# A change to a kernel

A Trainium2 kernel in Tile. Each change is traced through the code before it is run; then its result is given, and at the end why.

## The inputs

From the reference program:

~~~python
D_MODEL = 1024
BATCH = 1
SEQ = 256
DEPTH = 4
GRID_W = 64
CTX_LEN = 256
N_MIXERS = 3
EPS = 1e-6
N_HEADS = 16
QK_NOPE = 64
QK_ROPE = 32
V_DIM = 64
Q_LORA = 256
KV_LORA = 128
ROPE_THETA = 10000.0
Q_BLOCK = 128
CONV_W = 31
SHORT_W = 3
POS_EMB = 33
FILTER_FO = 64
DECAY_FAST = 0.3
DECAY_SLOW = 1.5
DECAY_TARGET = 1e-2
D_FF = 2816
FFN_CONV_W = 3
N_A = (DEPTH + 2) // 3
N_B = (DEPTH + 1) // 3
N_C = DEPTH // 3
kernel_name = 'hybrid_mla_conformer_hyena_dit'
F32 = jnp.float32
~~~

The reference program's inputs, by name, type and shape:

~~~text
x: float32 [1, 256, 1024]
c: float32 [1, 1024]
ctx: float32 [1, 256, 1024]
c_ctx: float32 [1024]
ada_w: float32 [4, 1024, 6144]
ada_b: float32 [4, 6144]
norm_mix: float32 [4, 1024]
norm_ffn: float32 [4, 1024]
mla_w_dq: float32 [2, 1024, 256]
mla_q_norm: float32 [2, 256]
mla_w_uq: float32 [2, 256, 1536]
mla_w_dkv: float32 [2, 1024, 160]
mla_kv_norm: float32 [2, 128]
mla_w_ukv: float32 [2, 128, 2048]
mla_qk_gain: float32 [2, 2, 96]
mla_w_o: float32 [2, 1024, 1024]
cf_w_pw1: float32 [1, 1024, 2048]
cf_b_pw1: float32 [1, 2048]
cf_w_dw: float32 [1, 31, 1024]
cf_b_dw: float32 [1, 1024]
cf_ln_g: float32 [1, 1024]
cf_ln_b: float32 [1, 1024]
cf_w_pw2: float32 [1, 1024, 1024]
cf_b_pw2: float32 [1, 1024]
hy_w_in: float32 [1, 1024, 3072]
hy_b_in: float32 [1, 3072]
hy_w_short: float32 [1, 3, 3072]
hy_b_short: float32 [1, 3072]
hy_f_w1: float32 [1, 33, 64]
hy_f_b1: float32 [1, 64]
hy_f_w2: float32 [1, 64, 64]
hy_f_b2: float32 [1, 64]
hy_f_w3: float32 [1, 64, 2048]
hy_sin_freq: float32 [1, 64]
hy_skip: float32 [1, 1024]
hy_w_out: float32 [1, 1024, 1024]
hy_b_out: float32 [1, 1024]
ffn_w_up: float32 [4, 1024, 5632]
ffn_w_dw: float32 [4, 3, 2816]
ffn_b_dw: float32 [4, 2816]
ffn_w_down: float32 [4, 2816, 1024]
~~~

## The kernel

This version passes the check below. Parts that the changes do not touch are left out, as marked.

~~~python
import math
from itertools import chain
from contextlib import ExitStack
import numpy as np
import concourse.bass as bass
import concourse.tile as tile
from concourse import mybir
from concourse._compat import with_exitstack
from concourse.masks import make_identity
F32 = mybir.dt.float32
F32R = mybir.dt.float32r
I32 = mybir.dt.int32
AF = mybir.ActivationFunctionType
ALU = mybir.AluOpType
AX = mybir.AxisListType
P = 128
D = 1024
KT = D // P
T = 512
L = 256
DEPTH = 4
D_FF = 2816
NP = D_FF // P
N_HEADS = 16
NOPE = 64
PE = 32
HD = NOPE + PE
HG = 4
NG = N_HEADS // HG
QL = 256
KVL = 128
CW = QL + KVL + PE
CONV_W = 31
CPAD = (CONV_W - 1) // 2
CGRP = ((0, 2), (2, 4), (4, 6), (6, 8))
CBLK = ((0, 113, 0, 98, 0), (83, 128, 98, 98, 15), (181, 75, 196, 60, 15))
EPS = 1e-6
SEED, SEED_A, SEED_B = 0x5F200000, 1.6819481, 0.70399369
GRID_W = 64
POS_EMB = 33
FO = 64
RAW = 4
WB = 10
GB = 37
STEPS = 24
GROUPS = ((0, 8), (8, 16), (16, 22))
MAGIC = 12582912.0
TWO_PI_HI = 6.28125
TWO_PI_LO = 2.0 * math.pi - TWO_PI_HI
def r(ap):
    return ap.bitcast(F32R)
def _columns():
    spec = [
        ("norm_mix", DEPTH * KT), ("norm_ffn", DEPTH * KT), ("ada_b", DEPTH * 48),
        ("q_norm", 4), ("kv_norm", 2), ("gcol", 4),
        ("cf_b1", 16), ("cf_g", KT), ("cf_b", KT), ("cf_b2", KT),
        ("hy_bin", 24), ("hy_w", 72), ("hy_bs", 24), ("hy_skip", KT), ("hy_bo", KT), ("hy_f", 3),
        ("ffn_w", DEPTH * NP * 3), ("ffn_b", DEPTH * NP),
    ]
    off, at = {}, 0
    for name, n in spec:
        off[name] = (at, n)
        at += n
    return off, at
COLS, NCOL = _columns()
@with_exitstack
def kernel_body(ctx: ExitStack, tc: tile.TileContext, xT, cT, cB, ada0, ada2, adaT1, adaT2, adaT3, prm, rows, rope, w_c, w_uq, w_ukv, w_o,
                         w_p1, w_p2, w_hi1, w_hi0, w_ho, w_fup, w_fd0, w_fd1, w_fd2, f_w12, f_w3, ztab, decay, dft, c_dft, c_w, c_k, c_b, out,
                         layers=(0, 1, 2, 3), final=True):
    nc = tc.nc
    const = ctx.enter_context(tc.tile_pool(name="const", bufs=1))
    main = ctx.enter_context(tc.tile_pool(name="main", bufs=1))
    wp = ctx.enter_context(tc.tile_pool(name="wp", bufs=3))
    gp = ctx.enter_context(tc.tile_pool(name="gp", bufs=GB))
    sp = ctx.enter_context(tc.tile_pool(name="sp", bufs=4))
    pm = ctx.enter_context(tc.tile_pool(name="pm", bufs=7, space=bass.MemoryType.PSUM))
    pa = ctx.enter_context(tc.tile_pool(name="pa", bufs=1, space=bass.MemoryType.PSUM))
    def ps_mm():
        return pm.tile([P, T], F32, tag="mm", name="mm")
    def ps_tr():
        return pm.tile([P, T], F32, tag="mm", name="tr")
    def g_tile():
        return gp.tile([P, T], F32, tag="g", name="g")
    def e_tile(shape=None):
        return gp.tile(shape or [P, T], F32, tag="g", name="e")
    ident = const.tile([P, P], F32, name="ident")
    make_identity(nc, ident)
    ones = const.tile([P, P], F32, name="ones")
    nc.gpsimd.memset(ones, 1.0)
    eps = const.tile([P, 1], F32, name="eps")
    nc.gpsimd.memset(eps, EPS)
    cs = const.tile([P, KT, 2], F32, name="cs")
    nc.sync.dma_start(out=cs, in_=cT)
    par = const.tile([P, NCOL], F32, name="par")
    nc.scalar.dma_start(out=par, in_=prm)
    rowt = const.tile([P, 2, 2, 2, PE], F32, name="rowt")
    nc.scalar.dma_start(out=rowt, in_=rows)
    ropet = const.tile([P, 2, 2, PE], F32, name="ropet")
    nc.scalar.dma_start(out=ropet, in_=rope)
    def col(name, *dims):
        o, n = COLS[name]
        return par[:, o:o + n]
    spad = const.tile([P, KT, 32], F32, name="spad")
    nc.gpsimd.memset(spad, 0.0)
    nc.scalar.activation(out=spad[:, :, 0:2], in_=cs, func=AF.Silu)
    x = main.tile([P, KT, T], F32, name="x")
    flip = [0]
    w_fdn = (w_fd0, w_fd1, w_fd2)
    def load_w(src, *sizes, act=True):
        raw = wp.tile([P, 2048], F32, tag="raw", name="raw", bufs=RAW)
        nc.sync.dma_start(out=raw[:, 0:sum(sizes)], in_=src)
        res, at = [], 0
        for n in sizes:
            hi = wp.tile([P, 1024], F32, tag="w", name="whi", bufs=WB)
            lo = wp.tile([P, 1024], F32, tag="w", name="wlo", bufs=WB)
            part = raw[:, at:at + n]
            flip[0] += 1
            if act or flip[0] % 2:
                nc.scalar.activation(out=r(hi[:, 0:n]), in_=part, func=AF.Copy)
            else:
                nc.vector.tensor_copy(out=r(hi[:, 0:n]), in_=part)
            nc.vector.tensor_tensor(out=r(lo[:, 0:n]), in0=part, in1=hi[:, 0:n], op=ALU.subtract)
            res.append((hi[:, 0:n], lo[:, 0:n]))
            at += n
        return res
    def load_pair(src, m=KT, act=True):
        return [both(t, lambda a: a.rearrange("p (k m) -> p k m", k=m)) for t in load_w(src, m * P, m * P, act=act)]
    def mm3(ps, a, b, start, stop):
        ah, al = a
        bh, bl = b
        nc.tensor.matmul(out=ps, lhsT=r(ah), rhs=r(bh), start=start, stop=False)
        nc.tensor.matmul(out=ps, lhsT=r(ah), rhs=r(bl), start=False, stop=False)
        nc.tensor.matmul(out=ps, lhsT=r(al), rhs=r(bh), start=False, stop=stop)
    def both(t, f):
        return f(t[0]), f(t[1])
    def stt(o, a, s, b, op0, op1, **kw):
        nc.vector.scalar_tensor_tensor(out=o, in0=a, scalar=s, in1=b, op0=op0, op1=op1, **kw)
    def split(hi, lo, src):
        nc.scalar.activation(out=r(hi), in_=src, func=AF.Copy)
        nc.vector.tensor_tensor(out=r(lo), in0=src, in1=hi, op=ALU.subtract)
    def rsqrt_seed(eng, v, n, tag):
        y = sp.tile([P, n], F32, tag=tag + "y", name="rsy", bufs=2)
        eng.tensor_scalar(out=y.bitcast(I32), in0=v.bitcast(I32), scalar1=-0.5, scalar2=SEED, op0=ALU.mult, op1=ALU.add)
        return y, sp.tile([P, n], F32, tag=tag + "u", name="rsu", bufs=2)
    def rsqrt(v, n, tag):
        y, u = rsqrt_seed(nc.vector, v, n, tag)
        t = sp.tile([P, n], F32, tag=tag + "t", name="rst", bufs=2)
        stt(u, v, -SEED_B, y, ALU.mult, ALU.mult)
        nc.vector.tensor_tensor(out=u, in0=u, in1=y, op=ALU.mult)
        stt(y, u, SEED_A, y, ALU.add, ALU.mult)
        nc.vector.tensor_tensor(out=u, in0=v, in1=y, op=ALU.mult)
        nc.vector.tensor_tensor(out=u, in0=u, in1=y, op=ALU.mult)
        nc.vector.tensor_scalar(out=t, in0=u, scalar1=0.375, scalar2=-1.25, op0=ALU.mult, op1=ALU.add)
        nc.vector.tensor_tensor(out=t, in0=t, in1=u, op=ALU.mult)
        stt(y, t, 1.875, y, ALU.add, ALU.mult)
        return y
    def rsqrt_side(v, n, tag):
        eng = nc.gpsimd
        y, u = rsqrt_seed(eng, v, n, tag)
        t = sp.tile([P, n], F32, tag=tag + "t", name="rst", bufs=2)
        for i in range(2):
            eng.tensor_tensor(out=u, in0=y, in1=y, op=ALU.mult)
            eng.tensor_tensor(out=u, in0=u, in1=v, op=ALU.mult)
            if i == 0:
                eng.tensor_scalar(out=t, in0=u, scalar1=-SEED_B, scalar2=SEED_A, op0=ALU.mult, op1=ALU.add)
            else:
                eng.tensor_scalar(out=t, in0=u, scalar1=0.375, scalar2=-1.25, op0=ALU.mult, op1=ALU.add)
                eng.tensor_tensor(out=t, in0=t, in1=u, op=ALU.mult)
                eng.tensor_scalar(out=t, in0=t, scalar1=1.875, scalar2=None, op0=ALU.add)
            eng.tensor_tensor(out=y, in0=y, in1=t, op=ALU.mult)
        return y
    def warm(func, after):
        t = sp.tile([P, 1], F32, tag="warm", name="warm", bufs=2)
        nc.scalar.activation(out=t, in_=after, func=func)
    mods = {}
    def mod_tile(li):
        if li not in mods:
            mods[li] = main.tile([P, 48, 2], F32, tag="mod", name="mod", bufs=2)
        return mods[li]
    def ada_group(li, g):
        mod_tile(li)
        ps = pa.tile([P, T], F32, tag="ada", name="ada")
        for k in range(KT):
            raw = wp.tile([P, 2048], F32, tag="raw", name="raw", bufs=RAW)
            nc.sync.dma_start(out=raw, in_=(ada0, None, ada2)[li][k * P:(k + 1) * P, g * 2048:(g + 1) * 2048])
            for c in range(4):
                nc.tensor.matmul(out=ps[32 * c:32 * c + 32, :], lhsT=spad[:, k, :], rhs=raw[:, c * T:(c + 1) * T],
                                 start=(k == 0), stop=(k == KT - 1))
            if k < KT - 1:
                yield
        sb = e_tile()
        nc.scalar.activation(out=sb, in_=ps, func=AF.Copy)
        late.append((li, g, sb))
        yield
    late = []
    def settle():
        if not late:
            return
        li, g, sb = late.pop()
        tr = ps_tr()
        for q in range(4):
            nc.tensor.transpose(out=tr[:, q * P:(q + 1) * P], in_=sb[:, q * P:(q + 1) * P], identity=ident)
        o = COLS["ada_b"][0] + li * 48 + g * 16
        nc.vector.tensor_tensor(
            out=mods[li][:, g * 16:(g + 1) * 16, :].rearrange("p (c q) s -> p q c s", c=4),
            in0=tr.rearrange("p (q c j) -> p q c j", q=4, c=4)[:, :, :, 0:2],
            in1=par[:, o:o + 16].rearrange("p (c q) -> p q c", c=4).unsqueeze(3).to_broadcast([P, 4, 4, 2]),
            op=ALU.add)
    asum = sp.tile([P, 48, 2, 2], F32, tag="asum", name="asum", bufs=1)
    def ada_side(li, src, o0):
        m = mod_tile(li)
        sb = [e_tile() for _ in range(4)]
        for i in range(4):
            nc.sync.dma_start(out=sb[i], in_=cB[:, i * T:(i + 1) * T])
            nc.scalar.activation(out=sb[i], in_=sb[i], func=AF.Silu)
        yield
        for u in range(o0 // 2, 24):
            raw = wp.tile([P, 2048], F32, tag="raw", name="raw", bufs=RAW)
            nc.sync.dma_start(out=raw, in_=src[u - o0 // 2])
            with tc.high_priority(offset=-100):
                for q in range(2):
                    for i in range(4):
                        t = e_tile()
                        nc.vector.tensor_tensor(out=t, in0=raw[:, q * D + (i % 2) * T:q * D + (i % 2 + 1) * T], in1=sb[i], op=ALU.mult)
                        nc.scalar.activation(out=t, in_=t, func=AF.Copy, accum_out=asum[:, 2 * u + q, i // 2, i % 2:i % 2 + 1])
            if u % 8 == 7:
                v = slice(2 * u - 14, 2 * u + 2)
                o = COLS["ada_b"][0] + li * 48 + 2 * u - 14
                nc.vector.tensor_tensor(out=m[:, v], in0=asum[:, v, :, 0], in1=asum[:, v, :, 1], op=ALU.add)
                nc.vector.tensor_tensor(out=m[:, v], in0=m[:, v], in1=par[:, o:o + 16].unsqueeze(2).to_broadcast([P, 16, 2]),
                                        op=ALU.add)
            yield
    filler = [iter(())]
    units = [0]
    spare = [iter(())]
    def fill(n=1):
        for _ in range(n):
            settle()
            if next(filler[0], 1) is None:
                units[0] += 1
    side = [iter(()), 0, 0, 0]
    def step():
        side[1] += 1
        if side[1] * side[3] // STEPS > side[2]:
            side[2] += 1
            next(side[0], None)
    def use(n):
        for _ in range(n):
            if next(spare[0], 1) is not None:
                fill()
    def need(n):
        while units[0] < n:
            was = units[0]
            fill()
            if units[0] == was:
                break
    class Sq:
        def __init__(self, c0):
            self.c0, self.acc, self.n, self.parts = c0, None, [0, 0], {}
# ... lines 260 to 272 left out
    HH = main.tile([P, KT, T], F32, name="hh")
    HL = main.tile([P, KT, T], F32, name="hl")
    class Norm:
        def __init__(self, li, which, sq):
            self.sq, self.li, self.c = sq, li, 24 * which
            self.g = col("norm_ffn" if which else "norm_mix")[:, li * KT:(li + 1) * KT]
            self.a = None
            self.y, self.R = {}, {}
        def sums(self, s, alone=False):
            ps = ps_tr()
            for t in range(2):
                for i, q in enumerate(self.sq.parts[s]):
                    nc.tensor.matmul(out=ps[:, t:t + 1], lhsT=q[:, s * L + t * P:s * L + (t + 1) * P], rhs=ones[:, 0:1],
                                     start=i == 0, stop=i == 1)
            v = sp.tile([P, 2], F32, tag="tv", name="tv")
            nc.scalar.activation(out=v, in_=ps[:, 0:2], func=AF.Identity, scale=1.0 / D, bias=eps)
            y = rsqrt(v, 2, "n") if alone else rsqrt_side(v, 2, "n")
            self.y[s] = e_tile()
            for t in range(2):
                nc.scalar.activation(out=self.y[s][:, t * P:(t + 1) * P], in_=ident, func=AF.Copy, scale=y[:, t:t + 1])
        def spread(self, s):
            self.R[s] = ps_mm()
            nc.tensor.matmul(out=self.R[s][:, s * L:(s + 1) * L], lhsT=ones, rhs=self.y[s][:, 0:L], start=True, stop=True)
        def apply(self, s):
            if s not in self.R:
                self.spread(s)
            R = self.R[s]
            v = slice(s * L, (s + 1) * L)
            self.m = mods[self.li]
            if self.a is None:
                self.a = sp.tile([P, KT, 2], F32, tag="moda", name="moda")
# ... lines 304 to 314 left out
    def update_x(li, which, o, ps, a, b, sq=None, bias=None):
        m = mods[li]
        src = ps
        if bias is not None:
            src = e_tile()
            nc.scalar.activation(out=src[:, a:b], in_=ps[:, a:b], func=AF.Identity, bias=bias)
        for s in range(a // L, b // L):
            v = slice(s * L, (s + 1) * L)
            stt(x[:, o, v], src[:, v], m[:, 24 * which + 16 + o, s:s + 1], x[:, o, v], ALU.mult, ALU.add)
        if sq is not None and b > sq.c0:
            sq.add(o, max(a, sq.c0), b)
    def unit(w, h, ps, a, b, at=None, during=None):
        n = w[0].shape[1]
        at = a if at is None else at
        for k in range(n):
            mm3(ps[:, at:at + b - a], both(w, lambda t: t[:, k, :]), both(h, lambda t: t[:, k, a:b]), k == 0, k == n - 1)
            if during is not None and k == during[0]:
                during[1]()
    def tail(get, h, upd, nxt, c0, after=None, mid=None):
# ... lines 334 to 379 left out
        def his(i, v):
            for k in range(KT):
                for q in range(2):
                    for wq in w[i][q]:
                        nc.tensor.matmul(out=banks[i][q][:, v], lhsT=r(wq[:, k, :]), rhs=r(HH[:, k, v]),
                                         start=k == 0 and wq is w[i][q][0], stop=False)
        def los(i, v):
            for k in range(KT):
                for q in range(2):
                    nc.tensor.matmul(out=banks[i][q][:, v], lhsT=r(w[i][q][0][:, k, :]), rhs=r(HL[:, k, v]),
                                     start=False, stop=k == KT - 1)
# ... lines 391 to 408 left out
    def proj_out(li, srcs, a, c0, sq, bias=None, mid=None):
        nxt = None
        if c0 == 0:
            need((24, 32, 32)[li])
            nxt = lambda: Norm(li, 1, sq)
        def upd(o, ps, p, q):
            update_x(li, 0, o, ps, p, q, sq, None if bias is None else bias[:, o:o + 1])
        return tail(lambda u, **kw: load_pair(srcs[u], **kw), a, upd, nxt, c0, fill, mid) or sq
    def two(ap):
        return ap.rearrange("p (s t) -> p s t", s=2)
    def ffn(li, nm):
# ... lines 420 to 432 left out
        G = {}
        def post(j, pg, pu):
            t = e_tile()
            nc.scalar.activation(out=t[:, c0:T], in_=pg[:, c0:T], func=AF.Identity, bias=bd[:, li, j:j + 1],
                                 scale=wd[:, li, j, 1:2])
            t2, p2 = two(t)[:, s0:2, :], two(pg)[:, s0:2, :]
            stt(t2[:, :, 1:L], p2[:, :, 0:L - 1], wd[:, li, j, 0:1], t2[:, :, 1:L], ALU.mult, ALU.add)
            stt(t2[:, :, 0:L - 1], p2[:, :, 1:L], wd[:, li, j, 2:3], t2[:, :, 0:L - 1], ALU.mult, ALU.add)
            nc.scalar.activation(out=t[:, c0:T], in_=t[:, c0:T], func=AF.Silu)
            nc.vector.tensor_tensor(out=t[:, c0:T], in0=t[:, c0:T], in1=pu[:, c0:T], op=ALU.mult)
            G[j] = (g_tile(), g_tile())
            split(G[j][0][:, c0:T], G[j][1][:, c0:T], t[:, c0:T])
        class Rows:
            def __init__(self, i, j0):
                self.i, self.j0 = i, j0
            def __getitem__(self, at):
                return G[self.j0 + at[1]][self.i][:, at[2]]
        nsq = Sq(0)
        def down(gi):
            j0, j1 = GROUPS[gi]
            end = gi == len(GROUPS) - 1
            def upd(o, ps, p, q):
                update_x(li, 1, o, ps, p, q, nsq if end and li != layers[-1] else None)
                if li == 3 and end:
                    nc.sync.dma_start(out=out[:, o, :], in_=x[:, o, L:T])
            nxt = (lambda: Norm(li + 1, 0, nsq)) if end and li != layers[-1] else None
            return tail(lambda u: load_pair(w_fdn[gi][li, u], j1 - j0), (Rows(0, j0), Rows(1, j0)), upd, nxt, c0, step)
        load = lambda j, **kw: load_pair(w_fup[li, j], **kw)
# ... lines 461 to 464 left out
        for j in range(NP):
            if j > 1:
# ... lines 467 to 472 left out
                if li == 1 and j == 3:
                    spare[0] = spectra_half(1, half_load(1, nc.sync))
                elif j % 2:
                    next(spare[0], None)
# ... lines 477 to 480 left out
    def mla(li, nm):
# ... lines 482 to 487 left out
        for u in range(2):
            w += [both(t, lambda a: a.rearrange("p (k c) -> p k c", k=2)) for t in load_w(w_c[j, u], 2 * CW, 2 * CW)]
        if li == layers[0]:
            spill()
        widths = ((0, QL), (QL, QL + KVL), (QL + KVL, CW))
# ... lines 493 to 495 left out
        def squeeze(s):
            ss = sp.tile([P, 6], F32, tag="css", name="css")
# ... lines 498 to 509 left out
        def turn(s):
            v = slice(s * L, (s + 1) * L)
            for i in ((2, 0, 1) if s or not qt else (2,)):
                tr = ps_tr()
                for t in range(2 * s, 2 * s + 2):
                    nc.tensor.transpose(out=tr[:, t * P:(t + 1) * P], in_=cn[t][:, i * P:(i + 1) * P], identity=ident)
                ch, cl = cT_[i]
                nc.scalar.activation(out=r(ch[:, v]), in_=tr[:, v], func=AF.Copy, scale=gains[i])
                stt(r(cl[:, v]), tr[:, v], gains[i], ch[:, v], ALU.mult, ALU.subtract)
# ... lines 519 to 541 left out
        def rope_into(mul, dst, src, w, t, nh):
# ... lines 543 to 545 left out
            sw = sp.tile([P, nh, PE], F32, tag="sw%d" % nh, name="sw", bufs=2)
# ... lines 547 to 556 left out
        def k_rope(t):
            rope_into(nc.vector.tensor_tensor, kp[:, t:t + 1, :], cn[t][:, QL + KVL:CW].unsqueeze(1), 1, t, 1)
        Oh, Ol = HH, HL
        gc = sp.tile([P, 2], F32, tag="gc", name="gc", bufs=1)
# ... lines 561 to 565 left out
        def project(g, t):
# ... lines 567 to 570 left out
            if t == 0:
                st = sp.tile([P, 4, 3 * HG], F32, tag="hst", name="hst", bufs=2)
                if qt:
                    nc.vector.memset(st[:, 0:qt, HG:3 * HG], 1.0)
                vt = wp.tile([P, 4, L], F32, tag="w", name="vt", bufs=WB)
# ... lines 576 to 600 left out
        def normalize(g, part):
# ... lines 602 to 609 left out
            for t in (2 * part, 2 * part + 1):
# ... lines 611 to 613 left out
                if t >= qt:
                    qv = qr[t][:, :, 0:NOPE]
                    mul(out=qv, in0=qv, in1=ry[:, t % 2, HG:2 * HG].unsqueeze(2).to_broadcast([P, HG, NOPE]), op=ALU.mult)
                    xr = sp.tile([P, HG, PE], F32, tag="xr", name="xr", bufs=2)
# ... lines 618 to 620 left out
        QK, PR = {}, {}
# ... lines 622 to 635 left out
        SC = {}
        def scores(n, part):
            Q, K = QK[n]
            if part == 0:
                SC[n] = ({}, sp.tile([P, 4], F32, tag="mx", name="mx"), sp.tile([P, 4], F32, tag="sm", name="sm"))
# ... lines 641 to 668 left out
        PT = {}
        todo = [(2, 0, 4), (2, 1, 4)] + ([(0, 0, 2)] if qt == 0 else [])
        def flip_p(n, i):
            t0, k2, ks = todo[i]
            prob = PR[n]
            tr = ps_tr()
            for kk in range(2):
                for t in range(2):
                    nc.tensor.transpose(out=tr[:, (2 * kk + t) * P:(2 * kk + t + 1) * P],
                                        in_=prob[t0 + t][:, (2 * k2 + kk) * P:(2 * k2 + kk + 1) * P], identity=ident)
            th = g_tile()
            nc.scalar.activation(out=th, in_=tr, func=AF.Copy)
            PT[n, i] = th
        OP = {}
# ... lines 683 to 699 left out
        def prepare(g, part):
            if g < NG:
                for t in (2 * part, 2 * part + 1):
                    project(g, t)
                normalize(g, part)
# ... lines 705 to 746 left out
    def conformer(li, nm):
        h = (HH, HL)
        b1 = col("cf_b1")
        raw = e_tile()
        nc.sync.dma_start(out=raw[:, 0:3 * P], in_=c_dft)
        dh, dl = g_tile(), g_tile()
        split(dh[:, 0:3 * P], dl[:, 0:3 * P], raw[:, 0:3 * P])
        brow = [e_tile(), e_tile()]
        KA = [[e_tile(), e_tile()] for _ in range(2)]
        for hc in range(2):
            nc.sync.dma_start(out=brow[hc], in_=c_b[:, hc * T:(hc + 1) * T])
            for i in range(2):
                nc.sync.dma_start(out=KA[hc][i], in_=ka_d[:, hc, i, :])
        blocks = [(s, b) for s in range(2) for b in range(3)]
        ng = len(CGRP)
        ysum = sp.tile([P, 6, ng], F32, tag="ysum", name="ysum", bufs=1)
        nc.gpsimd.memset(ysum, 0.0)
        vsum = sp.tile([P, 6, ng], F32, tag="yvar", name="yvar", bufs=1)
        nc.gpsimd.memset(vsum, 0.0)
        shift = sp.tile([P, 6], F32, tag="yshift", name="yshift", bufs=1)
        U, Y, VT, Z = [], {}, {}, {}
        nb = CBLK[1][3]
        def flip_in(g, s, b):
            c0, c1 = CGRP[g]
            w = (c1 - c0) * P
            t0, n = CBLK[b][0:2]
            ps = ps_tr()
            for c in range(c0, c1):
                nc.tensor.transpose(out=ps[0:n, (c - c0) * P:(c - c0 + 1) * P], in_=U[c][:, s * L + t0:s * L + t0 + n],
                                    identity=ident)
            vh, vl = duo(w)
            split(vh[0:n, 0:w], vl[0:n, 0:w], ps[0:n, 0:w])
            VT[g, s, b] = (vh[0:n, 0:w], vl[0:n, 0:w])
# ... lines 780 to 810 left out
        def layer_norm(s):
            v = slice(3 * s, 3 * s + 3)
            mean, d, var = [sp.tile([P, 3], F32, tag="ln%d" % i, name="ln%d" % i, bufs=2) for i in range(3)]
# ... lines 814 to 821 left out
            off = sp.tile([P, 3], F32, tag="lno", name="lno", bufs=2)
# ... lines 823 to 830 left out
        def conv(g, *todo):
            n = len(todo)
            for i in range(n + 2):
                for f, at in ((back, i - 2), (freq, i - 1), (flip_in, i)):
                    if 0 <= at < n:
                        for s, b in todo[at]:
                            f(g, s, b)
                yield
        def duo(w):
            if w == T:
                return g_tile(), g_tile()
            t = g_tile()
            return t[:, 0:w], t[:, w:2 * w]
        active = []
        def run():
            for c in list(active):
                if next(c, 1) is not None:
                    active.remove(c)
        def glu(o, pa_, pg, a, b):
            if o == len(U):
                U.append(e_tile())
            sg = U[o][:, a:b]
            nc.scalar.activation(out=sg, in_=pg, func=AF.Sigmoid, bias=b1[:, 8 + o:9 + o])
            stt(sg, pa_, b1[:, o:o + 1], sg, ALU.add, ALU.mult)
# ... lines 855 to 884 left out
        def turn(s):
            v_ = slice(s * L, (s + 1) * L)
            for o in range(KT):
                ps = ps_tr()
                for b in range(3):
                    o0, n = CBLK[b][2:4]
                    nc.tensor.transpose(out=ps[:, s * L + o0:s * L + o0 + n], in_=Y[o // 4, s, b][0:n, (o % 4) * P:(o % 4 + 1) * P],
                                        identity=ident[0:n, 0:n])
                v = e_tile()
                nc.scalar.activation(out=v[:, v_], in_=ps[:, v_], func=AF.Silu, scale=col("cf_g")[:, o:o + 1],
                                     bias=col("cf_b")[:, o:o + 1])
                split(HH[:, o, v_], HL[:, o, v_], v[:, v_])
        turn(0)
        return proj_out(li, w_p2, h, 0, Sq(0), bias=col("cf_b2"), mid=lambda: turn(1))
    def sin_layer(dst, ps, b, fr):
        t = e_tile()[0:FO, 0:L]
        m = e_tile()[0:FO, 0:L]
        nc.vector.tensor_scalar(out=t, in0=ps, scalar1=b, scalar2=fr, op0=ALU.add, op1=ALU.mult)
        nc.vector.tensor_scalar(out=m, in0=t, scalar1=1.0 / (2.0 * math.pi), scalar2=MAGIC, op0=ALU.mult, op1=ALU.add)
        nc.vector.tensor_scalar(out=m, in0=m, scalar1=MAGIC, scalar2=None, op0=ALU.subtract)
        stt(t, m, -TWO_PI_HI, t, ALU.mult, ALU.add)
        stt(t, m, -TWO_PI_LO, t, ALU.mult, ALU.add)
        lim = float(np.nextafter(np.float32(math.pi), np.float32(0)))
        nc.vector.tensor_scalar(out=t, in0=t, scalar1=lim, scalar2=-lim, op0=ALU.min, op1=ALU.max)
        nc.scalar.activation(out=dst, in_=t, func=AF.Sin)
    dram = ctx.enter_context(tc.tile_pool(name="dram", bufs=1, space=bass.MemoryType.DRAM))
    kf_d = dram.tile([P, 4, 1024], F32, name="kf_d")
    ka_d = dram.tile([P, 2, 2, T], F32, name="ka_d")
    rn = const.tile([P, KT], F32, name="rn")
    def w_tile(name):
        return wp.tile([P, 1024], F32, tag="w", name=name, bufs=WB)
    def spectra_load():
        w12 = e_tile()[0:FO, 0:2 * FO].rearrange("p (i c) -> p i c", i=2)
        nc.scalar.dma_start(out=w12, in_=f_w12)
        z = e_tile()
        nc.scalar.dma_start(out=z[0:POS_EMB, 0:L], in_=ztab)
        cw, ck = w_tile("cw"), e_tile()
        nc.scalar.dma_start(out=ck[0:CONV_W, 0:2 * P], in_=c_k)
        nc.scalar.dma_start(out=cw[0:CONV_W, :], in_=c_w)
        return (w12, z, cw, ck), half_load(0, nc.scalar)
    def half_load(hc, queue):
        w3, dec = [e_tile(), e_tile()], [e_tile(), e_tile()]
        raw = wp.tile([P, 2048], F32, tag="raw", name="fraw", bufs=RAW)
        for w in range(2):
            queue.dma_start(out=w3[w][0:FO], in_=f_w3[:, w * D + hc * T:w * D + (hc + 1) * T])
        for t in range(2):
            queue.dma_start(out=dec[t], in_=decay[:, t * D + hc * T:t * D + (hc + 1) * T])
        queue.dma_start(out=raw[:, 0:1024], in_=dft[:, 0:1024])
        return w3, dec, raw
# ... lines 934 to 956 left out
    def spectra_half(hc, loaded):
        w3, dec, raw = loaded
# ... lines 959 to 961 left out
        fwd = lambda t, a, b: (fh[t][:, a:b], fl[t][:, a:b])
        ab, asum = [], []
        for t in range(2):
            pf, pb = ps_mm(), ps_mm()
            for w, ps in ((0, pf), (1, pb)):
                nc.tensor.matmul(out=ps, lhsT=h2[:, t * P:(t + 1) * P], rhs=w3[w][0:FO, :], start=True, stop=True)
            f, b, s, d = e_tile(), e_tile(), e_tile(), e_tile()
            nc.vector.tensor_tensor(out=f, in0=pf, in1=dec[t], op=ALU.mult)
            nc.vector.tensor_tensor(out=b, in0=pb, in1=dec[t], op=ALU.mult)
            if t == 0:
                nc.vector.memset(b[0:1, :], 0.0)
            nc.vector.tensor_tensor(out=s, in0=f, in1=b, op=ALU.add)
            nc.vector.tensor_tensor(out=d, in0=b, in1=f, op=ALU.subtract)
            hl4 = [g_tile() for _ in range(4)]
            split(hl4[0], hl4[1], s)
            split(hl4[2], hl4[3], d)
            ab.append(((hl4[0], hl4[1]), (hl4[2], hl4[3])))
            stt(f, f, -1.0, f, ALU.mult, ALU.max)
            stt(b, b, -1.0, b, ALU.mult, ALU.max)
            nc.vector.tensor_tensor(out=f, in0=f, in1=b, op=ALU.add)
            asum.append(f)
            yield
        kf = [[e_tile(), e_tile()] for _ in range(2)]
        for fcol, w in ((0, 0), (1, 0), (2, 1), (3, 1)):
            ps = ps_mm()
            for t in range(2):
                mm3(ps, fwd(t, fcol * P, (fcol + 1) * P), ab[t][w], t == 0, t == 1)
            f2, im = fcol % 2, fcol // 2
            for j in range(2):
                nc.scalar.activation(out=kf[j][f2][:, im * L:(im + 1) * L], in_=ps[:, j * L:(j + 1) * L], func=AF.Copy)
            if fcol % 2:
                yield
        ps = ps_mm()
        for t in range(2):
            mm3(ps[0:32, :], fwd(t, 2 * P, 2 * P + 32), ab[t][0], t == 0, t == 1)
        for j in range(2):
            nc.scalar.activation(out=kf[j][0][0:1, L:T], in_=ps[0:1, j * L:(j + 1) * L], func=AF.Copy)
            for f2 in range(2):
                nc.sync.dma_start(out=kf_d[:, 2 * hc + j, f2 * T:(f2 + 1) * T], in_=kf[j][f2])
        nps = ps_tr()
        for c in range(4):
            for t in range(2):
                nc.tensor.matmul(out=nps[:, c:c + 1], lhsT=asum[t][:, c * P:(c + 1) * P], rhs=ones[:, 0:1],
                                 start=(t == 0), stop=(t == 1))
        v = slice(4 * hc, 4 * hc + 4)
        nc.vector.tensor_scalar(out=rn[:, v], in0=nps[:, 0:4], scalar1=EPS, scalar2=None, op0=ALU.add)
        nc.vector.reciprocal(out=rn[:, v], in_=rn[:, v])
        yield
    def hyena(li, nm):
        h = (HH, HL)
        part = {}
        def keep(o, pa_, pb_):
            part[o] = (pa_, pb_)
        load = lambda o, **kw: load_pair(w_hi1[o], **kw)
        head(nm, load, keep)
        w_next = load(2, act=True)
        df, di = load_w(dft, 1024, 1024)
        fwd = both(df, lambda t: t.rearrange("p (k f) -> p k f", k=2))
        inv = both(di, lambda t: t.rearrange("p (k t) -> p k t", k=4))
        kfs = []
        for hc in range(2):
            kf = wp.tile([P, 2048], F32, tag="raw", name="kf", bufs=RAW)
            nc.sync.dma_start(out=kf, in_=kf_d[:, 2 * hc:2 * hc + 2, :].rearrange("p j c -> p (j c)"))
            kfs.append(kf.rearrange("p (j f i c) -> p j f i c", j=2, f=2, i=2))
        bi, ws, bs = col("hy_bin"), col("hy_w").rearrange("p (k w) -> p k w", w=3), col("hy_bs")
        mid = sp.tile([P, 24], F32, tag="mid", name="mid", bufs=1)
        nc.vector.tensor_tensor(out=mid, in0=bi, in1=ws[:, :, 1], op=ALU.mult)
        nc.vector.tensor_tensor(out=mid, in0=mid, in1=bs, op=ALU.add)
        def short(ps, i):
            t, a = e_tile(), e_tile()
            nc.scalar.activation(out=t, in_=ps, func=AF.Identity, bias=bi[:, i:i + 1])
            nc.scalar.activation(out=a, in_=ps, func=AF.Identity, scale=ws[:, i, 1:2], bias=mid[:, i:i + 1])
            t2, a2 = two(t), two(a)
            stt(a2[:, :, 1:L], t2[:, :, 0:L - 1], ws[:, i, 0:1], a2[:, :, 1:L], ALU.mult, ALU.add)
            stt(a2[:, :, 0:L - 1], t2[:, :, 1:L], ws[:, i, 2:3], a2[:, :, 0:L - 1], ALU.mult, ALU.add)
            return a
        def in_proj(w, i):
            ps = ps_mm()
            unit(w[i], h, ps, 0, T)
            return ps
        V, VT, Y = [], {}, {}
        skip = col("hy_skip")
        def flip_in(m):
            jj, s = divmod(m, 2)
            tr = ps_tr()
            for t in range(2):
                for c in range(2):
                    nc.tensor.transpose(out=tr[:, (2 * t + c) * P:(2 * t + c + 1) * P],
                                        in_=V[2 * jj + c][:, s * L + t * P:s * L + (t + 1) * P], identity=ident)
            VT[m] = (g_tile(), g_tile())
            split(VT[m][0], VT[m][1], tr)
        def freq(m, f):
            jj, s = divmod(m, 2)
            vt = VT[m]
            ps = ps_mm()
            for im in range(2):
                fc = 2 * im + f
                for t in range(2):
                    mm3(ps[:, im * L:(im + 1) * L], both(fwd, lambda a: a[:, t, fc * P:(fc + 1) * P]),
                        both(vt, lambda a: a[:, t * L:(t + 1) * L]), t == 0, t == 1)
            t1, t2 = e_tile(), e_tile()
            kk = kfs[jj // 2][:, jj % 2, f]
            nc.vector.tensor_tensor(out=two(t1), in0=two(ps), in1=kk, op=ALU.mult)
            nc.vector.tensor_tensor(out=t2[:, 0:L], in0=ps[:, 0:L], in1=kk[:, 1], op=ALU.mult)
            nc.vector.tensor_tensor(out=t2[:, L:T], in0=ps[:, L:T], in1=kk[:, 0], op=ALU.mult)
            nc.vector.tensor_tensor(out=t2[:, L:T], in0=t2[:, 0:L], in1=t2[:, L:T], op=ALU.subtract)
            nc.vector.tensor_tensor(out=t2[:, 0:L], in0=t1[:, 0:L], in1=t1[:, L:T], op=ALU.add)
            if f == 0:
                nc.gpsimd.tensor_copy(out=t2[0:1, :], in_=t1[0:1, :])
            Y[m, f] = (g_tile(), g_tile())
            split(Y[m, f][0], Y[m, f][1], t2)
        def back(m, c):
            jj, s = divmod(m, 2)
            o = 2 * jj + c
            ps = ps_mm()
            for f in range(2):
                for im in range(2):
                    mm3(ps[:, 0:L], both(Y[m, f], lambda a: a[:, im * L + c * P:im * L + (c + 1) * P]),
                        both(inv, lambda a: a[:, 2 * im + f, :]), f == 0 and im == 0, f == 1 and im == 1)
            vo = V[o][:, s * L:(s + 1) * L]
            nc.vector.tensor_scalar(out=vo, in0=vo, scalar1=skip[:, o:o + 1], scalar2=None, op0=ALU.mult)
            stt(vo, ps[:, 0:L], rn[:, o:o + 1], vo, ALU.mult, ALU.add)
        def conv():
            for st in range(21):
                m, i = divmod(st, 2)
                if m < 8 and i == 1 - m % 2:
                    flip_in(m)
                if 0 <= m - 1 < 8:
                    freq(m - 1, i)
                if st >= 5:
                    back((st - 5) // 2, (st - 5) % 2)
                yield
        work = conv()
        for o in range(KT):
            if o >= 2:
                w = w_next if o == 2 else load(o, act=True)
                part[o] = []
                for i in range(2):
                    part[o].append(short(in_proj(w, i), 8 + 8 * i + o))
                    next(work, None)
            else:
                part[o] = [short(part[o][i], 8 + 8 * i + o) for i in range(2)]
            V.append(g_tile())
            nc.vector.tensor_tensor(out=V[o], in0=part[o][1], in1=part[o][0], op=ALU.mult)
        zh, zl = [], []
        x0 = {}
        def gate(o):
            nc.vector.tensor_tensor(out=V[o], in0=V[o], in1=x0.pop(o), op=ALU.mult)
            a, b = g_tile(), g_tile()
            split(a, b, V[o])
            zh.append(a)
            zl.append(b)
        for u in range(4):
            w = load_pair(w_hi0[u], act=True)
            for c in range(2):
                o = 2 * u + c
                x0[o] = short(in_proj(w, c), o)
                next(work, None)
                if o < 6:
                    gate(o)
        for _ in work:
            pass
        gate(6)
        gate(7)
        class Cols:
            def __init__(self, ts):
                self.ts = ts
            def __getitem__(self, i):
                return self.ts[i[1]][:, i[2]]
        return proj_out(li, w_ho, (Cols(zh), Cols(zl)), 0, Sq(0), bias=col("hy_bo"))
    kas = []
    def spill():
        for i, ka in enumerate(kas):
            nc.sync.dma_start(out=ka_d[:, i // 2, i % 2, :], in_=ka)
    with tc.manual_schedule(engines={mybir.EngineType.PE}):
        filler[0] = chain(ada_group(0, 0), ada_group(0, 1), ada_group(0, 2), ada_group(2, 0))
        for i in range(4):
            nc.sync.dma_start(out=x[:, 2 * i:2 * i + 2, :], in_=xT[:, 2 * i:2 * i + 2, :])
        la, lb = spectra_load()
        pieces = chain(spectra(la), spectra_half(0, lb))
        sq = Sq(0)
        nm = Norm(layers[0], 0, sq)
        order = (1, 2, 0, 1, 1, 0, 1, 0)
        for i in range(8):
            for _ in range(order[i]):
                got = next(pieces)
                if got:
                    kas += got
            fill()
            if i == 0:
                for k in range(KT):
                    sq.add(k, 0, T)
            if i == 3:
                nm.sums(0)
        settle()
        nm.apply(0)
        spare[0] = pieces
        for i, li in enumerate(layers):
            nm = (mla, conformer, hyena)[li % 3](li, nm)
            nm = ffn(li, nm)
def _feat(a):
    a = np.asarray(a)
    n = a.shape[-1] // P
    return np.ascontiguousarray(np.moveaxis(a.reshape(a.shape[:-1] + (n, P)), -1, 0))
def _units(w, order):
    k, n = w.shape
    t = w.reshape(k // P, P, n // P, P).transpose(1, 2, 0, 3)
    return np.ascontiguousarray(np.stack([t[:, list(o)].reshape(P, -1) for o in order]))
def _tables():
    f32 = np.float32
    half = PE // 2
    inv = (f32(10000.0) ** (-(np.arange(0, half, 2, dtype=f32) / f32(half)))).astype(f32)
    rows = L // GRID_W
    row = np.repeat(np.arange(rows), GRID_W).astype(f32)
    cl = np.tile(np.arange(GRID_W), rows).astype(f32)
    ang = np.stack([row[:, None] * inv, cl[:, None] * inv], 1).astype(f32).astype(np.float64)
    c, s = np.cos(ang), np.sin(ang)
    cos = np.stack([c, c], 2).reshape(L, PE)
    sin = np.stack([-s, s], 2).reshape(L, PE)
    rope = np.stack([cos, sin]).reshape(2, 2, P, PE).transpose(2, 0, 1, 3).astype(f32)
    t = np.linspace(0.0, 1.0, L, dtype=f32)[:, None]
    bands = (POS_EMB - 1) // 2
    w = (f32(2.0 * math.pi) * np.arange(L, dtype=f32) / f32(L)).astype(f32)
    f = np.linspace(1e-4, bands - 1, bands, dtype=f32)
    fw = (w[:, None] * f[None, :]).astype(f32).astype(np.float64)
    z = np.concatenate([t.astype(np.float64), np.cos(fw), -np.sin(fw)], -1)
    ztab = z.T.astype(f32)
    lo, hi = math.log(1e-2) / 0.3, math.log(1e-2) / 1.5
    deltas = np.abs(np.linspace(lo, hi, D, dtype=f32))
    decay = np.exp((-t * deltas).astype(np.float64)).astype(f32)
    decay = decay.reshape(2, P, D).transpose(1, 0, 2).reshape(P, 2 * D)
    n = 2 * L
    th = 2.0 * np.pi * (np.outer(np.arange(L), np.arange(L)) % n) / n
    alt = 1.0 - 2.0 * (np.arange(L) % 2)
    fwd = np.zeros((L, n))
    fwd[:, 0:L] = np.cos(th)
    fwd[:, L:n] = np.sin(th)
    fwd[:, L] = alt
    inv_ = np.zeros((n, L))
    inv_[0:L] = 2.0 / n * np.cos(th).T
    inv_[0] = 1.0 / n
    inv_[L:n] = -2.0 / n * np.sin(th).T
    inv_[L] = alt / n
    dft = np.concatenate([fwd.reshape(2, P, n).transpose(1, 0, 2).reshape(P, -1),
                          inv_.reshape(4, P, L).transpose(1, 0, 2).reshape(P, -1)], 1).astype(f32)
    m = P
    hf = m // 2
    th = 2.0 * np.pi * (np.outer(np.arange(hf), np.arange(m)) % m) / m
    alt = 1.0 - 2.0 * (np.arange(m) % 2)
    c, s = np.cos(th), np.sin(th)
    sn = s.copy()
    sn[0] = alt
    g = np.concatenate([2.0 / m * c, 2.0 / m * s])
    g[0] = 1.0 / m
    g[hf] = alt / m
    c_dft = np.concatenate([np.concatenate([c, sn]).T, np.concatenate([sn, c]).T, g], 1).astype(f32)
    kk = np.arange(CONV_W) - CPAD
    tk = 2.0 * np.pi * (np.outer(kk, np.arange(hf)) % m) / m
    ca, sa = np.cos(tk), np.sin(tk)
    cn = ca.copy()
    cn[:, 0] = 1.0 - 2.0 * (kk % 2)
    c_k = np.concatenate([ca, cn, sa, -sa], 1).astype(f32)
    return rope, ztab, decay, dft, c_dft, c_k
def pack(i):
    i = {k: np.asarray(v) for k, v in i.items()}
    f32 = np.float32
    o = {}
    tok = np.concatenate([i["ctx"][0], i["x"][0]], 0)
    o["xT"] = tok.T.reshape(KT, P, T).transpose(1, 0, 2)
    o["cT"] = np.stack([i["c_ctx"], i["c"][0]], -1).reshape(KT, P, 2).transpose(1, 0, 2)
    o["cB"] = np.broadcast_to(np.concatenate([i["c_ctx"], i["c"][0]])[None], (P, 2 * D))
    o["ada0"] = i["ada_w"][0]
    o["ada2"] = i["ada_w"][2][:, 0:2048]
    for n in (1, 2, 3):
        a = i["ada_w"][n].T.reshape(24, 2, P, D).transpose(0, 2, 1, 3).reshape(24, P, 2 * D)
        o[f"adaT{n}"] = a[8:] if n == 2 else a
    gq = i["mla_qk_gain"]
    gcol = np.ones((P, 2, 2), f32)
    gcol[0:NOPE] = gq[:, :, 0:NOPE].transpose(2, 0, 1)
    hf = np.zeros((P, 3), f32)
    hf[0:FO] = np.stack([i["hy_f_b1"][0], i["hy_sin_freq"][0], i["hy_f_b2"][0]], -1)
    cols = {
        "norm_mix": _feat(i["norm_mix"]), "norm_ffn": _feat(i["norm_ffn"]), "ada_b": _feat(i["ada_b"]),
        "q_norm": _feat(i["mla_q_norm"]), "kv_norm": _feat(i["mla_kv_norm"]), "gcol": gcol,
        "cf_b1": _feat(i["cf_b_pw1"][0]),
        "cf_g": _feat(i["cf_ln_g"][0]), "cf_b": _feat(i["cf_ln_b"][0]), "cf_b2": _feat(i["cf_b_pw2"][0]),
        "hy_bin": _feat(i["hy_b_in"][0]), "hy_w": _feat(i["hy_w_short"][0]).transpose(0, 2, 1), "hy_bs": _feat(i["hy_b_short"][0]),
        "hy_skip": _feat(i["hy_skip"][0]), "hy_bo": _feat(i["hy_b_out"][0]), "hy_f": hf,
        "ffn_w": _feat(i["ffn_w_dw"]).transpose(0, 1, 3, 2), "ffn_b": _feat(i["ffn_b_dw"]),
    }
    prm = np.empty((P, NCOL), f32)
    for name, (at, n) in COLS.items():
        prm[:, at:at + n] = cols[name].reshape(P, n)
    o["prm"] = prm
    gp = gq[:, :, NOPE:]
    sw = gp.reshape(2, 2, 2, 2, 8)[:, :, :, ::-1, :].reshape(2, 2, PE)
    o["rows"] = np.broadcast_to(np.stack([gp, sw], 2)[None], (P, 2, 2, 2, PE))
    rope, ztab, decay, dft, c_dft, c_k = _tables()
    o["rope"] = rope
    wc = np.concatenate([i["mla_w_dq"], i["mla_w_dkv"]], -1)
    o["w_c"] = wc.reshape(2, 2, 4, P, CW).transpose(0, 1, 3, 2, 4).reshape(2, 2, P, 4 * CW)
    o["w_uq"] = i["mla_w_uq"].reshape(2, 2, P, 2, 2, HG * HD).transpose(0, 3, 2, 4, 1, 5).reshape(2, 2, P, 4 * HG * HD)
    o["w_ukv"] = i["mla_w_ukv"].reshape(2, KVL, 2, 1024).transpose(0, 2, 1, 3)
    pairs = [(2 * u, 2 * u + 1) for u in range(4)]
    o["w_o"] = np.stack([_units(w, pairs) for w in i["mla_w_o"]])
    o["w_p1"] = _units(i["cf_w_pw1"][0], [(a, 8 + a) for a in range(8)])
    o["w_p2"] = _units(i["cf_w_pw2"][0], pairs)
    o["w_hi1"] = _units(i["hy_w_in"][0], [(8 + a, 16 + a) for a in range(8)])
    o["w_hi0"] = _units(i["hy_w_in"][0], pairs)
    o["w_ho"] = _units(i["hy_w_out"][0], pairs)
    o["w_fup"] = np.stack([_units(w, [(a, NP + a) for a in range(NP)]) for w in i["ffn_w_up"]])
    for n, (a, b) in enumerate(GROUPS):
        o[f"w_fd{n}"] = np.stack([_units(w[a * P:b * P], pairs) for w in i["ffn_w_down"]])
    w12 = np.zeros((FO, 2, FO), f32)
    w12[0:POS_EMB, 0] = i["hy_f_w1"][0]
    w12[:, 1] = i["hy_f_w2"][0]
    o["f_w12"] = w12
    o["f_w3"] = i["hy_f_w3"][0]
    o["ztab"], o["decay"], o["dft"], o["c_dft"], o["c_k"] = ztab, decay, dft, c_dft, c_k
    o["c_w"] = i["cf_w_dw"][0]
    o["c_b"] = np.broadcast_to(i["cf_b_dw"], (P, D))
    return {k: np.ascontiguousarray(v) for k, v in o.items()}
_INS = ["xT", "cT", "cB", "ada0", "ada2", "adaT1", "adaT2", "adaT3", "prm", "rows", "rope", "w_c", "w_uq", "w_ukv", "w_o", "w_p1", "w_p2", "w_hi1", "w_hi0", "w_ho",
        "w_fup", "w_fd0", "w_fd1", "w_fd2", "f_w12", "f_w3", "ztab", "decay", "dft",
        "c_dft", "c_w", "c_k", "c_b"]
def kernel(**inputs):
    import concourse.bacc as _bacc
    from concourse.bass_utils import run_bass_kernel_spmd as _run
    packed = pack(inputs)
    nc = _bacc.Bacc("TRN2", target_bir_lowering=False, num_devices=1)
    arrays, args = {}, []
    for name in _INS:
        a = packed[name]
        arrays[f"in_{name}_dram"] = a
        args.append(nc.dram_tensor(f"in_{name}_dram", a.shape, mybir.dt.from_np(a.dtype), kind="ExternalInput").ap())
    args.append(nc.dram_tensor("out_0_dram", (P, KT, L), F32, kind="ExternalOutput").ap())
    with tile.TileContext(nc) as tc:
        kernel_body(tc, *args)
    res = _run(nc, [arrays], core_ids=[0])
    got = res.results[0]["out_0_dram"]
    return np.ascontiguousarray(got.transpose(2, 1, 0).reshape(1, L, D))
~~~

## The check

Each version is built for the chip and then run in the instruction-level simulator with its race detector on. The run must end, and the outputs must be finite and agree with the reference within bounds. A version can fail by a data race, a semaphore race, a deadlock, NaN or inf, wrong values, a read of memory that it has not written, or a refusal by the build. The simulator fills memory that was never written with NaN and refuses most reads of bytes that still belong to an earlier tile. Tile gives a tile its slot at its first write; tiles of one tag take their slots in the order in which the code first writes them, while other ready work may be reordered; a deadlock over slots is found when the kernel is built.

## Change 1, to the kernel above

~~~diff
--- before.py
+++ after.py
@@ -40,8 +40,8 @@
 POS_EMB = 33
 FO = 64
 RAW = 4
-WB = 10
-GB = 37
+WB = 14
+GB = 29
 STEPS = 24
 GROUPS = ((0, 8), (8, 16), (16, 22))
 MAGIC = 12582912.0
@@ -1159,6 +1159,8 @@
         for i, li in enumerate(layers):
             nm = (mla, conformer, hyena)[li % 3](li, nm)
             nm = ffn(li, nm)
+        if layers[-1] != 3:
+            nc.sync.dma_start(out=out, in_=x)
 def _feat(a):
     a = np.asarray(a)
     n = a.shape[-1] // P
~~~

### Trace

1. The diff, in order.
 - Hunk 1 changes `WB = 10` to 14: tag "w" of pool `wp`, [P,1024] F32 slots (`whi`, `wlo`, `vt`, `cw`).
 - Hunk 1 changes `GB = 37` to 29: tag "g" of pool `gp`, [P,512] F32 slots, serving both `g_tile` and `e_tile`.
 - Hunk 2 adds, after the layer loop, `nc.sync.dma_start(out=out, in_=x)` under `if layers[-1] != 3`.

2. Does the added DMA execute? `kernel` calls `kernel_body(tc, *args)` with `args` holding the inputs and `out`, so `layers` keeps its default (0, 1, 2, 3). `layers[-1]` is 3, the Python condition is false, and no instruction is emitted. The mismatch between `x` [P,8,512] and `out` [P,8,256] is never built.

3. Space. A "w" slot is 1024 × 4 = 4096 bytes per partition, and four more add 16384. A "g" slot is 512 × 4 = 2048 bytes, and eight fewer remove 16384. The net change is 0 bytes, so the old total stands. PSUM is untouched: 7 + 1 banks.

4. Do more "w" slots add a hazard? `load_w` allocates `whi`, `wlo` and writes both before use. Extra slots only delay reuse, and Tile orders release against rewrite. No index depends on WB. This closes.

5. Fewer "g" slots matter only if the code needs more than 29 tiles live at once. Tiles are first written in code order, and PE runs under `manual_schedule`, so a tile whose slot can be freed only by PE work behind a PE instruction that needs that tile would stall for ever. The question is the peak per stage.

6. Hyena, by hand. Eight `V`, then `work` runs steps 0 to 11 in the loop `o >= 2`. In the `w_hi0` loop, at o = 3 the step is 15, `freq(6,1)`. Live are V[3..7] (5), zh/zl for 0..2 (6), x0[3] (1), Y[5] and Y[6] (8), VT[6] and VT[7] (4), t1 and t2 (2): 26. At o = 5, step 17: V 3, z 10, x0 1, Y[6] and Y[7] 8, VT[7] 2, scratch 2: again 26. After the gates, 16 z tiles remain plus those of `proj_out`. This fits in 29.

7. FFN of layer 1 with `spectra_half(1, ...)`. `half_load` at j = 3 takes w3 (2) and dec (2). j = 5 runs t = 0, leaving ab 4 and asum 1. At j = 7, t = 1, on writing the last of `hl4`: ab[0] 4, asum[0] 1, f, b and d 3, hl4 4, which is 12. `G[j] = (g_tile(), g_tile())` keeps both halves until `down(0)`, since `GROUPS[0]` is (0, 8). With six or seven units posted that is 12 or 14 tiles. The sum is 24 to 26, besides anything unseen such as `h2`. The exact lag of `post` and the place of `down(0)` are in omitted lines. If `down(0)` comes after j = 9, G holds at least 16 while ab 8, asum 2 and kf 4 are live: 30, above 29. If it comes before, this stage fits.

8. `ada_side` holds `sb`, four "g" tiles, from its first `next` through u = 23. It advances by `step`, passed to `tail` as `after` in `down`. From `down(0)` on, four more slots stay occupied, plus its scratch `t`.

9. Conformer. `brow` 2, `KA` 4 and `dh`, `dl` 2 are allocated at the start and are needed by the convolution: 8 fixed. `U` is eight tiles, each freed only after `flip_in`. `turn` reads `Y[o // 4, s, b]`, so Y grows to 2 × 2 × 3 = 12 tiles. In group g = 2, with U[4..7] live and the second half of Y being opened: 8 + 4 + 12 = 24. `conv` then keeps three stages in flight: `flip_in` at i, `freq` at i − 1, `back` at i − 2. Each VT is one tile through `duo(256)`, so two live VT, two or more Z, and the scratch of `freq` reach about 29 with one block per stage; two blocks per stage exceed it. The block grouping and the bodies of `freq` and `back` are left out, so this is close to or above the limit.

10. MLA holds `cn` for four token tiles, the `cT_` pairs, `prob` tiles per head and three `PT`; their tags are mostly in omitted lines, and no total can be formed.

11. Weighing. Space, operands and the inert DMA close. Values cannot change, since no arithmetic moves. The only live risk is slot exhaustion at 29 in the conformer convolution or the layer 1 FFN, where printed tiles already reach 24 to 30 before unseen scratch. Under fixed PE order an overrun would be a cycle found at build. The forecast leans to a deadlock, with a pass still quite possible because the decisive counts are partly unseen.

Verdict before the run: it deadlocks (chance of passing: 42 in 100).

### Result

The version deadlocked.

~~~text
DeadlockException: Deadlock detected!
Tile hst_18131 (needed by I-18132, InstMemset from kernel.py::574) is waiting for a slot of tag 'hst' (without tag= or offset=, a tile's tag is its name) of pool 'sp' (bufs=2); all of that tag's slots are held by hst_17702, hst_17848.
Tile g_9611 (needed by I-9613, InstActivation from kernel.py::139) is waiting for a slot of tag 'g' (without tag= or offset=, a tile's tag is its name) of pool 'gp' (bufs=29); all of that tag's slots are held by e_9229, e_9230, e_9231, e_9232, e_9244, e_9429, e_9605, g_9027, g_9028, g_9085, g_9086, g_9155, g_9156, g_9225, g_9226, g_9317, g_9318, g_9413, g_9414, g_9417, g_9418, g_9419, g_9420, g_9438, g_9439, g_9440, g_9441, g_9515, g_9516.
Tile raw_10004 (needed by I-10005, InstDMACopy from kernel.py::111) is waiting for a slot of tag 'raw' (without tag= or offset=, a tile's tag is its name) of pool 'wp' (bufs=4); all of that tag's slots are held by raw_9615, raw_9798, raw_9888, raw_9978.
If the tiles on a line above must be live at the same time, raise bufs= for their tag or give some of them another tag.
  line 1300, in kernel: with tile.TileContext(nc) as tc:
~~~

## Trying a fix

The 'g' line stops at a `split` target, likely `G[7]`, with `GB = 29` exhausted. Step 7 names this stage but not this count. Its holders fit seven G pairs (14), likely four DFT halves `g_9417` to `g_9420`, four `hl4` (`g_9438` to `g_9441`), `asum[0]`, `dec[1]`, four `ada_side` tiles and `t` `e_9605`: 29. Likely `down(0)` needs `G[7]` before it frees G. The 'raw' and 'hst' lines name later tiles, likely stalled behind. The next `t` adds four `hl4` and a second `asum`; with nine G pairs before `down(0)`, demand is likely 37. Eight slots must go. Raising GB beside `WB = 14` costs space, so `hl4` moves into the added 'w' slots: two halves per [P,1024] tile, two tiles per `t`.

~~~diff
--- before.py
+++ after.py
@@ -973,5 +973,5 @@
             nc.vector.tensor_tensor(out=s, in0=f, in1=b, op=ALU.add)
             nc.vector.tensor_tensor(out=d, in0=b, in1=f, op=ALU.subtract)
-            hl4 = [g_tile() for _ in range(4)]
+            hl4 = [wt[:, i * T:(i + 1) * T] for wt in (w_tile("hls"), w_tile("hld")) for i in range(2)]
             split(hl4[0], hl4[1], s)
             split(hl4[2], hl4[3], d)
~~~

Eight 512-wide halves leave 'g', so the recounted peak falls from 37 to 29, with no slot spare. They take four 'w' slots, the number that `WB = 14` added to a working 10, and the space total is unchanged. Values and dtypes stay the same. The risks are a left-out 'g' tile at the peak, and hyena or layer 3, which may need more than 29 where no `hl4` is live. A pass is more likely than not. Chance of passing: 75 in 100.

The patched version passed the check.

The run confirms that moving `hl4` into 'w' slots ends the stall, and that the later stages also build with 29 'g' slots. The patched version was not run on a chip. The patch cures the fault for the check. It gives up up to four of the added 'w' slots while `hl4` lives. "four `ada_side` tiles", `dec[1]` and "likely 37" rest on left-out lines, and "Eight slots must go" is unproven. The ids support the first two: `e_9229` to `e_9232` fit the four `sb`. After their eight DMA and `Silu` instructions, the four tiles of `half_load` would end at `e_9244`, which is `dec[1]`. `dec[0]` had already been read when the first `hl4` tiles were written, so the four `e` tiles in a row are not `w3` and `dec`.

## Why change 1 failed

Tiles of one tag take their slots in code order. A tile waits for ever when every holder's last use needs that tile, or a tile written after it in the same tag. Every unit of `down(0)` reads all of `GROUPS[0]`, and the later turns of `spectra_half` read what its earlier turns left on the tag. `GB = 37` protected these lines before the change.

On a chip. The build stops while the instructions are being ordered, so no program exists and nothing reaches a chip.

The trace in hindsight. Step 7 decided it: it found the right stage, `G` against `spectra_half`, but neither the full count nor the event.
- Step 7, "which is 12": it leaves out the `fh` and `fl` that `fwd` still reads, likely four tiles, so 16.
- Step 7, "With six or seven units posted": the ids put `G[5]` before the turn at j = 5, so the turn at j = 7 likely follows `G[7]`, with eight units and 16 tiles posted. The sum there would be 32, not 24 to 26, before the four `sb` of step 8 are added.
- Step 7, "If it comes before, this stage fits": it does not fit. The stall is on `G[7]`, which every unit of `down(0)` needs.
- Step 8, "From `down(0)` on": by the ids the four `sb` tiles are likely `e_9229` to `e_9232`, taken right after `G[3]`, so they already hold slots when `G[7]` stalls, before `down(0)`.
- Step 9, "two blocks per stage exceed it": the layer 1 conformer precedes this `ffn`, and its 'g' tiles got their slots at 29. The printed lines do not show how many blocks ran per stage.

Steps 7 and 9 rested on left-out lines. The patched version kept the inert DMA and the space total of steps 2 and 3 and passed. It also shows that hyena, which step 6 put at 26, builds with 29 slots.

To carry over. When a change cuts `bufs` for a tag shared by several interleaved producers, count at each new tile everything on that tag whose last reader is written later, including a suspended generator's loaded inputs and split tables.
